# A change to a kernel

A Trainium2 kernel in Tile. Each change is traced through the code before it is run; then its result is given, and at the end why.

## The inputs

From the reference program:

~~~python
D_MODEL = 1024
BATCH = 1
SEQ = 2048
DEPTH = 1
GRID_W = 64
CTX_LEN = 256
D_MIX = D_MODEL
RET_DIM = 64
RET_WIDTH = D_MIX // 2
RET_HEADS = RET_WIDTH // RET_DIM
RWKV_DIM = 64
RWKV_WIDTH = D_MIX - RET_WIDTH
RWKV_HEADS = RWKV_WIDTH // RWKV_DIM
DECAY_LORA = 64
ICLR_LORA = 64
GATE_LORA = 128
CHUNK = 128
CONV_W = 3
N_EXPERTS = 16
EC_CAPACITY = 2
D_EXPERT = D_MODEL
ROPE_BASE = 10000.0
NORM_EPS = 1e-6
RWKV_GN_EPS = 64e-5
RET_COLS = 5 * RET_WIDTH
RWKV_SPLITS = (RWKV_WIDTH, RWKV_WIDTH, RWKV_WIDTH, DECAY_LORA, DECAY_LORA, ICLR_LORA, GATE_LORA, GATE_LORA)
RWKV_COLS = sum(RWKV_SPLITS)
D_IN = RET_COLS + RWKV_COLS
kernel_name = 'hybrid_retention_rwkv7_ecmoe_dit_layer'
_drawn_inputs = setup_inputs
def setup_inputs(seed: int = 0) -> dict:
    key = jax.random.key(seed)
    ks = jax.random.split(key, 24)
    nrm = lambda k, shape, s: s * jax.random.normal(k, shape, jnp.float32)
    L, D, W, E, F = DEPTH, D_MODEL, RWKV_WIDTH, N_EXPERTS, D_EXPERT
    return {
        'x': nrm(ks[0], (BATCH, SEQ, D), 1.0),
        'c': nrm(ks[1], (BATCH, D), 1.0),
        'ctx': nrm(ks[2], (BATCH, CTX_LEN, D), 1.0),
        'c_ctx': nrm(ks[3], (D,), 1.0),
        'w_mod': nrm(ks[4], (L, D, 6 * D), 0.5 * D ** -0.5),
        'b_mod': nrm(ks[5], (L, 6 * D), 0.02),
        'norm_gains': 1.0 + nrm(ks[6], (L, 4, D), 0.1),
        'w_in': nrm(ks[7], (L, D, D_IN), D ** -0.5),
        'rwkv_conv': jnp.array([0.3, 1.0, 0.3], jnp.float32)[None, :, None] + nrm(ks[8], (L, CONV_W, RWKV_COLS), 0.05),
        'rwkv_w0': jnp.linspace(-6.0, -1.0, W, dtype=jnp.float32) + nrm(ks[9], (L, 2, W), 0.1),
        'rwkv_w2': nrm(ks[10], (L, 2, DECAY_LORA, W), 0.5 * DECAY_LORA ** -0.5),
        'rwkv_a0': nrm(ks[11], (L, W), 0.1),
        'rwkv_a2': nrm(ks[12], (L, ICLR_LORA, W), 0.5 * ICLR_LORA ** -0.5),
        'rwkv_g2': nrm(ks[13], (L, 2, GATE_LORA, W), GATE_LORA ** -0.5),
        'rwkv_k_k': 0.85 + nrm(ks[14], (L, W), 0.05),
        'rwkv_k_a': 1.0 + nrm(ks[15], (L, W), 0.05),
        'rwkv_r_k': nrm(ks[16], (L, W), 0.1),
        'rwkv_lnx_w': 1.0 + nrm(ks[17], (L, W), 0.1),
        'rwkv_lnx_b': nrm(ks[18], (L, W), 0.02),
        'w_out': nrm(ks[19], (L, D_MIX, D), D_MIX ** -0.5),
        'w_router': nrm(ks[20], (L, D, E), D ** -0.5),
        'w_gate': nrm(ks[21], (L, E, D, F), D ** -0.5),
        'w_up': nrm(ks[22], (L, E, D, F), D ** -0.5),
        'w_down': nrm(ks[23], (L, E, F, D), F ** -0.5),
    }
def setup_inputs(seed=0):
    import zlib
    import numpy as np
    out = dict(_drawn_inputs(seed))
    spreads = {}
    factors = {'rwkv_lnx_b': 6.423}
    for name, (base, spread) in spreads.items():
        noise = np.random.default_rng([zlib.crc32(name.encode()), seed]).standard_normal(out[name].shape)
        drawn = base * np.exp(spread * noise) if base else spread * noise
        out[name] = __import__('jax').numpy.asarray(drawn.astype(out[name].dtype))
    for name, factor in factors.items():
        out[name] = (out[name] * factor).astype(out[name].dtype)
    return out
~~~

## The kernel

This version passes the check below. Parts that the changes do not touch are left out, as marked.

~~~python
from contextlib import ExitStack
import numpy as np
import concourse.bass as bass
import concourse.tile as tile
from concourse import mybir
from concourse._compat import with_exitstack
F32 = mybir.dt.float32
F32R = mybir.dt.float32r
BF16 = mybir.dt.bfloat16
I32 = mybir.dt.int32
AF = mybir.ActivationFunctionType
OP = mybir.AluOpType
AX = mybir.AxisListType
PSUM = bass.MemoryType.PSUM
D = 1024
T = 2048
TC = 256
HD = 64
W = 512
KT = 8
# ... lines 21 to 27 left out
def constants():
# ... lines 29 to 45 left out
    off = np.concatenate([(j // 16) < (t // 16), (j // 16) > (t // 16)], 1).astype(f)
# ... lines 47 to 65 left out
class K:
    pass
@with_exitstack
def body(ctx: ExitStack, tc, a, out, scratch, stop=None, only=None):
    nc = tc.nc
    g = K()
    consts = ctx.enter_context(tc.tile_pool(name="consts", bufs=1))
    ident = consts.tile([128, 128], F32, name="ident")
# ... lines 74 to 95 left out
        return bass.AP(tensor=ap.tensor, offset=ap.offset, ap=[[0, 128], [1, n]])
# ... lines 97 to 99 left out
    def columns_phase():
        with ExitStack() as es:
# ... lines 102 to 104 left out
            u.wp = es.enter_context(tc.tile_pool(name="uw", bufs=2))
# ... lines 106 to 109 left out
            u.pps = pps = es.enter_context(tc.tile_pool(name="up", bufs=1, space=PSUM))
# ... lines 111 to 123 left out
            for j in range(2):
                wm.append(pool.tile([128, KT, 256], F32, name="wm", bufs=2))
                nc.sync.dma_start(out=wm[j], in_=wv[:, :, 256 * j:256 * j + 256])
            raw = pool.tile([128, 128], F32, name="praw")
# ... lines 128 to 142 left out
            def normed(src, n, rows):
                xt = one.tile([128, D], F32, name="hx", bufs=3)
                for r0, ap in rows:
                    nc.sync.dma_start(out=xt[r0:r0 + ap.shape[0], :], in_=ap)
                junk = one.tile([128, D], BF16, name="hjunk")
                ss = one.tile([128, 1], F32, name="hss", bufs=4)
                nc.scalar.activation(junk[:n], xt[:n], AF.Square, accum_out=ss[:n])
                nc.scalar.activation(ss[:n], ss[:n], AF.Sqrt, scale=1.0 / D, bias=eps1[:n])
                nc.vector.reciprocal(ss[:n], ss[:n])
                nc.vector.tensor_scalar(xt[:n], xt[:n], ss[:n], None, op0=OP.mult)
                return xt
            def turned(tiles, n, k):
                pt = pps.tile([128, 512], F32, name="ht", bufs=2)
                for i, xt in enumerate(tiles):
                    nc.tensor.transpose(pt[:, i * n:(i + 1) * n], xt[:n, 128 * k:128 * k + 128], ident[:n, :n])
                return pt
# ... lines 159 to 177 left out
            def tiles_of(s, t0, m):
                src = ctx_d if s else x_d
                return [normed(src, 128, [(0, src[t0 + j:t0 + j + 128, :])]) for j in range(0, m, 128)]
            def new():
                return (big.tile([128, KT, WIDTH], F32R, name="hi"), big.tile([128, KT, WIDTH], F32R, name="lo"))
# ... lines 183 to 198 left out
            def prepare(segs):
                hi, lo = new()
                edges(segs, hi, lo)
                for s, t0, m, c in steps(segs):
                    xs = tiles_of(s, t0, m)
# ... lines 204 to 215 left out
            hi, lo = new()
            wait = pool.tile([128, KT, 768], F32, name="wait")
            spot = lambda s, t0: 0 if s else 256 + t0
            for s, t0, m, c in steps(PARTS[0]):
                xs = tiles_of(s, t0, m)
                for k in range(KT):
                    o = spot(s, t0)
                    nc.vector.tensor_copy(wait[:, k, o:o + m], turned(xs, 128, k)[:, :m])
            hx = normed(x_d, 4, [(0, x_d[511:513, :]), (2, x_d[1279:1281, :])])
            pt = pps.tile([128, 512], F32, name="pz", bufs=2)
            for j in range(8):
                if j >= 2:
                    wm.append(pool.tile([128, KT, 256], F32, name="wm", bufs=2))
# ... lines 229 to 251 left out
            for s, t0, m, c in steps(PARTS[0]):
                for k in range(KT):
                    o = spot(s, t0)
                    modulated(wait[:, k, o:o + m], k, s, hi[:, k, c:c + m], lo[:, k, c:c + m], m)
# ... lines 256 to 258 left out
            u.tp = es.enter_context(tc.tile_pool(name="ut", bufs=1))
# ... lines 260 to 263 left out
            for i, segs in enumerate(PARTS):
# ... lines 265 to 270 left out
                nxt = []
                u_cols(u, hi, lo, pieces, lambda: nxt.append(prepare(PARTS[i + 1])) if i + 1 < len(PARTS) else None)
                if nxt:
                    hi, lo = nxt[0]
                    mod_rows(u, range(8 * i, 8 * i + 8))
    MK = 2
    def mod_rows(u, pieces):
        for j in pieces:
            cols = slice(2048 + 256 * j, 2048 + 256 * j + 256)
            acc = u.tp.tile([128, 256], F32, name="macc")
# ... lines 281 to 297 left out
    def u_cols(u, hi, lo, pieces, between):
        wp, tp, pps, lnb = u.wp, u.tp, u.pps, u.lnb
# ... lines 300 to 303 left out
        def weights(*cols):
# ... lines 305 to 307 left out
            for k in range(0, KT, 2):
                raw = wp.tile([128, 2, 256], F32, name="wraw", bufs=2)
# ... lines 310 to 338 left out
        tp = sub.enter_context(tc.tile_pool(name="ul", bufs=1, reuse_waits="tile"))
# ... lines 340 to 346 left out
        for pi, (s, t0, n, _) in enumerate(pieces):
# ... lines 348 to 368 left out
        for pi, (s, t0, n, _) in enumerate(pieces):
# ... lines 370 to 383 left out
        tp = sub.enter_context(tc.tile_pool(name="uk", bufs=1, reuse_waits="tile"))
# ... lines 385 to 434 left out
        ps = pps.tile([128, 512], F32, name="pz", bufs=2)
# ... lines 436 to 458 left out
    def in_order(op):
        return lambda *args, **kw: tc.keep_in_program_order(op(*args, **kw))
    mm, turn = in_order(nc.tensor.matmul), in_order(nc.tensor.transpose)
    SLOTS = 14
    RAWS = 3
# ... lines 464 to 469 left out
    def rwkv():
        with ExitStack() as es:
            one = es.enter_context(tc.tile_pool(name="s1", bufs=1))
            pps = es.enter_context(tc.tile_pool(name="sp", bufs=1, space=PSUM))
# ... lines 474 to 481 left out
            Dn, Dt = (one.tile([128, 16, 64], F32, name=n) for n in ("D", "Dt"))
# ... lines 483 to 495 left out
            class Job:
# ... lines 497 to 500 left out
                def loads(self):
                    d, col = self.d, self.col
                    def load(src, x):
                        nc.sync.dma_start(out=x.rearrange("p (h t) -> p h t", h=4),
                                          in_=src[:, :, col:col + NB].rearrange("h p t -> p h t"))
                        return x
# ... lines 507 to 565 left out
                def corners(self, q):
                    d, xp = self.d, self.e[:, 0:512].rearrange("p (t j) -> p t j", j=32)
                    for b2 in range(2):
                        r0 = 64 * q + 32 * b2
                        src = self.ab[r0:r0 + 32, q].rearrange("p m h (y z t) -> p t y z (m h)", y=2, z=2)[:, :, b2]
# ... lines 571 to 623 left out
                def solve(self):
# ... lines 625 to 658 left out
                    for m in self.o2:
                        self.pt[m] = one.tile([128, 2, 4, C], F32, name="ptt", bufs=3)
                        for q in range(2):
                            ps = pps.tile([128, 4, 128], F32, name="pD", bufs=2)[:, :, 0:C]
                            for s in range(4):
                                for hh in range(2):
                                    mm(ps[H[hh], s, :], self.at[H[q], m, s, 64 * hh:64 * hh + 64],
                                       y[m][H[q], 2 * s + hh, :], start=True, stop=True)
                            act.copy(out=self.pt[m][:, q], in_=ps)
                        yield
                def chain(self):
# ... lines 670 to 672 left out
                    for m in self.o2:
                        for q in self.o2:
                            c = 2 * m + q
                            z = Z[d]
                            if z is not None:
                                for h in range(8):
                                    s, hh = h // 2, h % 2
                                    mm(pus[hh][H[q], s, :], self.pt[m][H[hh], q, s, :], z[H[hh], s, :],
# ... lines 681 to 684 left out
                            yield
                            if not (self.last and c == (0 if d else 3)):
                                for h in range(8):
                                    s, hh = h // 2, h % 2
                                    mm(pz[H[hh], s, :], self.bkt[m, q][:, s, 64 * hh:64 * hh + 64],
# ... lines 690 to 698 left out
                            yield
                            if not self.ctx:
                                for h in range(8):
                                    s, hh = h // 2, h % 2
                                    o = pys[hh][H[q], s, :]
                                    mm(o, self.r[H[hh], s, c, :], z[H[hh], s, :], start=True, stop=False)
                                    mm(o, self.rb[m, q][:, h, :], uv[:, q, m, hc(h)], start=False, stop=True)
                                if q == self.o2[1]:
                                    yo = one.tile([128, W], F32, name="yo", bufs=2)
                                    for hh in range(2):
                                        act.copy(out=by_hh(yo)[:, hh], in_=pys[hh])
                                    nc.sync.dma_start(out=self.store[128 * m:128 * m + 128, :], in_=yo)
                            yield
            jobs = []
            for i in range(9):
                for d in range(2):
# ... lines 715 to 720 left out
                    jobs.append(Job(d, col, g.v[t0:t0 + NB, :], y0, i == 0, i == 8))
            def ahead(job):
                r = {i: [] for i in range(20)}
                r[0].append(job.loads)
                r[AT_LOAD] += [job.loads_b, job.decays]
                r[AT_DEC].append(job.decays_b)
                for i, (m, q) in enumerate((m, q) for m in job.o2 for q in job.o2):
                    r[AT_PROD + i].append(lambda m=m, q=q: job.product(m, q))
                for q in range(2):
                    r[AT_DIAG + q].append(lambda q=q: job.corners(q))
                for i in range(3):
                    r[AT_INV + i].append(lambda i=i: job.inverses(5 * i, 5 * i + 5))
                for q in range(2):
                    r[AT_INV + 2 + q].append(lambda q=q: job.off_diagonal(q))
                for i, dst in enumerate((Dn, Dt)):
                    for q in range(2):
                        r.setdefault(AT_SPREAD + i, []).append(lambda dst=dst, q=q: job.spread(dst, q))
# ... lines 738 to 749 left out
            chain = iter(())
            for j, job in enumerate(jobs):
                nxt = ahead(jobs[j + 1]) if j + 1 < len(jobs) else {}
                job.values()
                solve = job.solve()
                for i in range(SLOTS):
                    next(chain, None)
# ... lines 757 to 759 left out
                    next(solve)
# ... lines 761 to 764 left out
                    for f in side.get(SLOTS + i, []) + nxt.get(i, []):
                        f()
                side = nxt
                chain = job.chain()
            for _ in chain:
                fill(F_END)
            for _ in columns:
                pass
    AT_LOAD, AT_DEC, AT_PROD, AT_DIAG, AT_INV, AT_SPREAD = 2, 4, 5, 9, 11, 14
    F_START, F_SLOT, F_CUT, F_END = 6, 7.8, 1, 8
    def ret_columns(es, stage):
        wp = es.enter_context(tc.tile_pool(name="rw", bufs=KT))
        pool = es.enter_context(tc.tile_pool(name="rp", bufs=2))
        pps = es.enter_context(tc.tile_pool(name="rps", bufs=1, space=PSUM))
# ... lines 779 to 792 left out
        def states(i, kx, k, v, S):
            ps = pps.tile([128, 2, 4, HD], F32, name="pr", bufs=1)
            for d in range(2):
                for h in range(8):
                    mm(ps[H[h % 2], d, h // 2, :], (kx, k)[d][:, hc(h)], v[:, hc(h)], start=True, stop=True)
            f = pool.tile([128, W], F32, name="ru")[:, 0:256]
            act.copy(out=f.rearrange("p (s e) -> p s e", e=HD), in_=ps[:, 0])
# ... lines 800 to 809 left out
        def raw_weights(j, k, raw):
            nc.sync.dma_start(out=raw, in_=wv[:, k, W * j:W * j + W])
            return raw
        def weights(raw):
            hi, lo = wp.tile([128, W], F32R, name="rwh"), wp.tile([128, W], F32R, name="rwl")
            act.copy(out=hi, in_=raw)
            vec.tensor_sub(lo, raw, hi.bitcast(F32))
            return hi, lo
# ... lines 818 to 828 left out
        nxt, raws = [], []
        for n, (j, kind, i) in enumerate(todo):
            if nxt:
                w, nxt = nxt, []
# ... lines 833 to 837 left out
            for k in range(KT):
                for z, (x, y) in enumerate(((0, 0), (0, 1), (1, 0))):
                    mm(ps, h[:, x, k, :], w[k][y], start=(k == 0 and z == 0), stop=(k == KT - 1 and z == 2))
                    if k < KT - 1 or z < 2:
                        yield
                if k == 0 and n + 1 < len(todo):
                    ahead = fetch(*todo[n + 1])
                if len(w) < KT:
                    w.append(weights(raws.pop(0)))
                if i == 0 and j < 4 and k:
                    nxt.append(weights(raws.pop(0)))
                lead = k if i == 0 else k - 8 if i == 1 else -9
                if j < 4 and 0 <= lead + RAWS < KT:
                    raws.append(raw_weights(j + 1, lead + RAWS, pool.tile([128, W], F32, name="rwr", bufs=RAWS)))
# ... lines 852 to 865 left out
            yield True
            if kind == "v":
                back = states(i, kx, kt, u, back)
                yield True
# ... lines 870 to 873 left out
    g.x1, g.h2 = scratch("s_x1", [T, D]), scratch("s_h2", [T, D])
    NT = T // 128
    late = ctx.enter_context(tc.tile_pool(name="late", bufs=1))
    logits = late.tile([128, NT, 16], F32, name="logits")
    def out_phase():
        with ExitStack() as es:
            one = es.enter_context(tc.tile_pool(name="o1", bufs=1))
            two = es.enter_context(tc.tile_pool(name="o2", bufs=2))
            pps = es.enter_context(tc.tile_pool(name="op", bufs=1, space=PSUM))
# ... lines 883 to 893 left out
            rows = {n: one.tile([128, D], F32, name="row_" + n) for n in ("gt", "sh2", "sc2")}
            lnw = one.tile([128, W], F32, name="lnw")
            wr = one.tile([128, KT, 16], F32, name="wr")
            wh = one.tile([128, KT, D], F32R, name="woh")
            wl = one.tile([128, KT, D], F32R, name="wol")
            def weights():
                nc.scalar.dma_start(out=wr, in_=a["w_router"].rearrange("l (k p) e -> p (l k) e", p=128))
                wo = a["w_out"].rearrange("l (k p) n -> p (l k) n", p=128)
                for k in range(KT):
                    raw = one.tile([128, D], F32, name=("xt", "h2", "hT")[k % 3])
                    nc.scalar.dma_start(out=raw, in_=wo[:, k, :])
                    nc.scalar.copy(out=wh[:, k, :], in_=raw)
                    nc.vector.tensor_sub(wl[:, k, :], raw, wh[:, k, :].bitcast(F32))
                for i, (name, src) in enumerate((("gt", g.mod[0:1, :]), ("sh2", g.mod[1:2, :]), ("sc2", g.mod[2:3, :]))):
                    nc.scalar.dma_start(out=rows[name], in_=bcast(src, D))
                gain = one.tile([128, D], F32, name="xt")
                nc.scalar.dma_start(out=gain, in_=bcast(gains[1:2, :], D))
                nc.gpsimd.tensor_mul(rows["gt"], rows["gt"], gain)
                gain = one.tile([128, D], F32, name="h2")
                nc.scalar.dma_start(out=gain, in_=bcast(gains[2:3, :], D))
                nc.vector.scalar_tensor_tensor(rows["sc2"], rows["sc2"], 1.0, gain, op0=OP.add, op1=OP.mult)
# ... lines 915 to 918 left out
            def head_norm(x, eps):
                sq = one.tile([128, 2, W], F32, name="sq")
                nc.scalar.activation(sq, x, AF.Square)
                ss = two.tile([128, 16], F32, name="ss")
                nc.vector.tensor_reduce(ss, h16(sq), axis=AX.X, op=OP.add)
                rstd(ss, 1.0 / HD, eps)
                nc.vector.tensor_mul(h16(x), h16(x), ss[:, :, None].to_broadcast([128, 16, HD]))
            def advance(S, i):
                f = two.tile([128, 4, HD], F32, name="kvf")
# ... lines 928 to 935 left out
            class Chunk:
                def __init__(self, i):
                    self.i, self.r = i, slice(128 * i, 128 * i + 128)
                def turns(self):
# ... lines 940 to 942 left out
                    for j, n in enumerate(("qT", "kT")):
                        ps = pps.tile([128, 4, 128], F32, name="pt", bufs=2)
                        for s in range(4):
                            turn(ps[:, s, :], u[:, W * j + 128 * s:W * j + 128 * s + 128], ident)
                        t = one.tile([128, 4, 128], F32, name=n)
                        nc.scalar.copy(out=t, in_=ps)
                        self.T.append(t)
                def scores(self):
                    qT, kT = self.T
                    self.qds = two.tile([128, 2, 4, 128], F32, name="qds")
# ... lines 953 to 955 left out
                    for hh in range(2):
                        ps = pps.tile([128, 4, 128], F32, name="pt", bufs=2)
                        for s in range(4):
                            mm(ps[:, s, :], kT[H[hh], s, :], qT[H[hh], s, :], start=True, stop=True)
                        self.sm.append(one.tile([128, 2, 4, 128], F32, name="sm", bufs=4))
                        nc.vector.tensor_mul(self.sm[hh], ps[:, None].to_broadcast([128, 2, 4, 128]), rm[:, :, hh])
                def loads(self):
                    r = self.r
                    u = two.tile([128, 3 * W], F32, name="vg")
                    nc.sync.dma_start(out=u, in_=g.ret[r, 2 * W:])
                    Sb = two.tile([128, 4, HD], F32, name="Sb")
                    nc.sync.dma_start(out=Sb.rearrange("p s e -> p (s e)"), in_=g.rb[self.i])
                    ys = two.tile([128, 2, W], F32, name="ys")
# ... lines 969 to 976 left out
                def outputs(self, d, Sf):
                    u, Sb, yr = *self.parts[:2], self.yr
                    S = Sb if d else Sf
                    py = pps.tile([128, 2, 512], F32, name="py", bufs=1)
                    pyv = py[:, :, 0:256].rearrange("p z (s d) -> p z s d", d=HD)
                    for s in range(4):
                        for hh in range(2):
                            for th in range(2):
                                o = pyv[H[th], hh, s, :]
                                ts = slice(64 * th, 64 * th + 64)
                                mm(o, self.qds[H[hh], d, s, ts], S[H[hh], s, :], start=True, stop=False)
                                mm(o, self.sm[hh][:, d, s, ts], u[:, hc(2 * s + hh)], start=False, stop=True)
                    nc.scalar.copy(out=yr[:, d, :].rearrange("p (s z d) -> p z s d", z=2, d=HD), in_=pyv)
                def gated(self):
                    u, Sb, ys, bon, gs = self.parts
                    yr = self.yr
                    self.lat = lat = one.tile([128, D], F32, name="lat")
# ... lines 994 to 1001 left out
                def split(self):
                    self.lh = lh = one.tile([128, KT, 128], F32R, name="lh")
                    self.ll = ll = one.tile([128, KT, 128], F32R, name="ll")
                    for j in range(2):
                        ps = pps.tile([128, 4, 128], F32, name="pb", bufs=2)
                        for s in range(4):
                            turn(ps[:, s, :], self.lat[:, 512 * j + 128 * s:512 * j + 128 * s + 128], ident)
                        js = slice(4 * j, 4 * j + 4)
                        nc.scalar.copy(out=lh[:, js], in_=ps)
                        nc.vector.tensor_sub(ll[:, js], ps, lh[:, js].bitcast(F32))
                def mix(self, j):
                    if j == 0:
                        self.pm = pps.tile([128, 2, 512], F32, name="pm", bufs=1)
                    for k in range(KT):
                        for z, (x, w) in enumerate(((self.lh, wh), (self.lh, wl), (self.ll, wh))):
                            mm(self.pm[:, j, :], x[:, k, :], w[:, k, 512 * j:512 * j + 512],
                               start=(k == 0 and z == 0), stop=(k == KT - 1 and z == 2))
                def norms(self):
                    xt = one.tile([128, D], F32, name="xt")
                    nc.sync.dma_start(out=xt, in_=x_d[self.r, :])
                    pmf = self.pm.rearrange("p j n -> p (j n)")
                    junk = one.tile([128, D], BF16, name="junk")
                    self.t = t = one.tile([128, D], F32, name="h2")
                    ss = two.tile([128, 1], F32, name="s1_")
                    nc.scalar.activation(junk, pmf, AF.Square, accum_out=ss)
                    rstd(ss, 1.0 / D, eps1)
                    nc.vector.scalar_tensor_tensor(t, pmf, ss, rows["gt"], op0=OP.mult, op1=OP.mult)
                    nc.vector.tensor_add(xt, xt, t)
                    nc.scalar.dma_start(out=g.x1[self.r, :], in_=xt)
                    ss = two.tile([128, 1], F32, name="s2_")
                    nc.scalar.activation(junk, xt, AF.Square, accum_out=ss)
                    rstd(ss, 1.0 / D, eps1)
                    nc.vector.scalar_tensor_tensor(t, xt, ss, rows["sc2"], op0=OP.mult, op1=OP.mult)
                    nc.gpsimd.tensor_add(t, t, rows["sh2"])
                    nc.scalar.dma_start(out=g.h2[self.r, :], in_=t)
                def route(self):
                    hT = one.tile([128, KT, 128], F32, name="hT")
                    for j in range(2):
                        ps = pps.tile([128, 4, 128], F32, name="pb", bufs=2)
                        for s in range(4):
                            turn(ps[:, s, :], self.t[:, 512 * j + 128 * s:512 * j + 128 * s + 128], ident)
                        nc.scalar.copy(out=hT[:, 4 * j:4 * j + 4], in_=ps)
                    pl = pps.tile([128, 16], F32, name="pb", bufs=2)
                    for k in range(KT):
                        mm(pl, hT[:, k, :], wr[:, k, :], start=(k == 0), stop=(k == KT - 1))
                    nc.vector.tensor_copy(logits[:, self.i, :], pl)
            ch = [Chunk(i) for i in range(NT)]
            on = lambda i: 0 <= i < NT
            for i in range(-2, NT + 1):
# ... lines 1051 to 1075 left out
                    weights()
    if only != "m":
        out_phase()
    else:
        d_ = scratch("s_logits", [128, NT * 16])
        nc.sync.dma_start(out=logits.rearrange("p t e -> p (t e)"), in_=d_)
    if stop == "o":
        d_ = scratch("s_logits", [128, NT * 16])
        nc.sync.dma_start(out=d_, in_=logits.rearrange("p t e -> p (t e)"))
        return
# ... lines 1086 to 1092 stand in the diff
            aux = keep.tile([128, E_, NT, 5], BF16, name="aux")
# ... lines 1094 to 1100 stand in the diff
                top = one.tile([128, 257], F32, name="top")
                nc.sync.dma_start(out=top, in_=a["c_top"])
                same, before, part = top[:, 0:128], top[:, 128:256], top[:, 256:257]
                ex = one.tile([128, NT, E_], F32, name="ex")
                red = one.tile([128, NT], F32, name="red")
                b16 = lambda x: x[:, :, None].to_broadcast([128, NT, E_])
                nc.vector.tensor_reduce(red, logits, axis=AX.X, op=OP.max)
                nc.vector.tensor_sub(ex, logits, b16(red))
                nc.scalar.activation(ex, ex, AF.Exp)
                nc.vector.tensor_reduce(red, ex, axis=AX.X, op=OP.add)
                nc.vector.reciprocal(red, red)
                nc.vector.tensor_mul(ex, ex, b16(red))
                row = one.tile([16, T], F32, name="row")
                for j in range(4):
                    ps = pps.tile([16, 4, 128], F32, name="pr", bufs=2)
                    for i in range(4):
                        nc.tensor.transpose(ps[:, i, :], ex[:, 4 * j + i, :], ident)
                    nc.scalar.copy(out=row[:, 512 * j:512 * j + 512], in_=ps.rearrange("p i t -> p (i t)"))
                G = one.tile([128, 256], F32, name="G")
# ... lines 1120 to 1125 stand in the diff
                    nc.vector.tensor_copy(aux[:, :, :, 2 + j], rest)
                    if j < 2:
                        nc.vector.tensor_sub(rest, rest, aux[:, :, :, 2 + j])
                nc.vector.tensor_copy(aux[:, :, :, 0], part[:, :, None].to_broadcast([128, E_, NT]))
                for i in range(NT):
                    nc.gpsimd.memset(aux[:, :, i, 1], float(i))
                nc.gpsimd.iota(slots, pattern=[[1, CAP]], base=1, channel_multiplier=0,
# ... lines 1133 to 1139 stand in the diff
                for bit in range(28, -1, -2):
                    tr = one.tile([128, 3], I32, name="trial", bufs=2)
# ... lines 1142 to 1147 stand in the diff
                    nc.tensor.matmul(ps, same, cnt, start=True, stop=True)
                    if bit:
                        nc.vector.tensor_scalar(bits, bits, 2, None, op0=OP.logical_shift_right)
                    ok = one.tile([128, 3], I32, name="ok", bufs=2)
                    nc.vector.tensor_scalar(ok, ps, float(CAP), None, op0=OP.is_ge)
                    for i in range(3):
                        nc.vector.copy_predicated(thr, ok[:, i:i + 1], tr[:, i:i + 1])
                th = thr.bitcast(F32)
                gt = one.tile([128, 256], F32, name="gt")
                eq = one.tile([128, 256], F32, name="eq")
                n = one.tile([128, 2], F32, name="n")
                nc.vector.tensor_scalar(gt, G, th, 0.0, op0=OP.is_gt, op1=OP.add, accum_out=n[:, 0:1])
                nc.vector.tensor_scalar(eq, G, th, 0.0, op0=OP.is_equal, op1=OP.add, accum_out=n[:, 1:2])
# ... lines 1161 to 1164 left out
                nc.vector.tensor_scalar(need, ps[:, 0:1], -1.0, float(CAP), op0=OP.mult, op1=OP.add)
# ... lines 1166 to 1169 left out
                nc.vector.tensor_tensor_scan(cum, ones, eq, 0.0, OP.mult, OP.add)
                nc.vector.tensor_scalar(cum, cum, need, None, op0=OP.is_le)
# ... lines 1172 to 1174 left out
                nc.vector.tensor_tensor_scan(cum, ones, sel, 0.0, OP.mult, OP.add)
# ... lines 1176 to 1179 left out
                nc.vector.scalar_tensor_tensor(sel, cum, offs, sel, op0=OP.add, op1=OP.mult)
                for j in range(2):
                    ps = pps.tile([128, 128], F32, name="pr", bufs=2)
                    nc.tensor.transpose(ps, sel[:, 128 * j:128 * j + 128], ident)
                    nc.vector.tensor_copy(pos[:, j, :], ps)
            experts(es, aux, pos, slots, first, take)
    def weights(es):
        wp = es.enter_context(tc.tile_pool(name="ew", bufs=3))
        hp_ = es.enter_context(tc.tile_pool(name="eh", bufs=5))
        gate_w = a["w_gate"].rearrange("l e (k p) f -> p (l e) k f", p=128)
        up_w = a["w_up"].rearrange("l e (k p) f -> p (l e) k f", p=128)
        down_w = a["w_down"].rearrange("l e (k p) d -> p (l e) k d", p=128)
        def sources():
            for e in range(E_):
                for j in range(4):
                    for w in (gate_w, up_w):
                        yield w[:, e, :, 256 * j:256 * j + 256], KT
# ... lines 1197 to 1207 stand in the diff
                s = slice(1024 * i, 1024 * i + 1024)
                nc.scalar.copy(out=h[:, s], in_=raw[:, s])
                engine.tensor_sub(l[:, s], raw[:, s], h[:, s].bitcast(F32))
            return v(h), v(l)
        return take
    def experts(es, aux, pos, slots, first, take):
# ... lines 1214 to 1284 stand in the diff
                wg, wu = split(), split()
                for i in range(2):
                    fs = slice(128 * i, 128 * i + 128)
                    pg = pps.tile([128, CAP], F32, name="pg", bufs=2)
                    for k in range(KT):
                        passes(pg, [w[:, k, fs] for w in wg], (st.hi[:, k, :], st.lo[:, k, :]), k == 0, k == KT - 1)
                    sg = two.tile([128, CAP], F32, name="sg")
                    nc.scalar.activation(sg, pg, AF.Silu)
                    pu = pps.tile([128, CAP], F32, name="pu", bufs=2)
                    for k in range(KT):
                        passes(pu, [w[:, k, fs] for w in wu], (st.hi[:, k, :], st.lo[:, k, :]), k == 0, k == KT - 1)
                    nc.vector.tensor_mul(sg, sg, pu)
# ... lines 1297 to 1304 stand in the diff
                for i in range(2):
                    f = 2 * j + i
                    for t in range(2):
# ... lines 1308 to 1337 stand in the diff
       "w_gate", "w_up", "w_down"]
_OUTS = [((1, 2048, 1024), 'float32')]
def kernel(**inputs):
    import concourse.bacc as _bacc
    from concourse.bass_utils import run_bass_kernel_spmd as _run
    nc = _bacc.Bacc("TRN2", target_bir_lowering=False, num_devices=1)
    arrays, args = {}, {}
    for name in INS:
        arr = np.ascontiguousarray(inputs[name])
# ... lines 1347 to 1355 left out
    with tile.TileContext(nc) as tc:
        body(tc, args, out.rearrange("b t d -> (b t) d"),
             lambda name, shape, dt=F32: tc.dram_tile(list(shape), dt, name=name))
    r = _run(nc, [arrays], core_ids=[0])
    return r.results[0]["out_0_dram"]
~~~

## The check

Each version is built for the chip and then run in the instruction-level simulator with its race detector on. The run must end, and the outputs must be finite and agree with the reference within bounds. A version can fail by a data race, a semaphore race, a deadlock, NaN or inf, wrong values, a read of memory that it has not written, or a refusal by the build. The simulator fills memory that was never written with NaN and refuses most reads of bytes that still belong to an earlier tile. Tile gives a tile its slot at its first write; tiles of one tag take their slots in the order in which the code first writes them, while other ready work may be reordered; a deadlock over slots is found when the kernel is built.

## Change 1, to the kernel above

~~~diff
--- before.py
+++ after.py
@@ -1086,7 +1086,7 @@
     g.acc = scratch("s_acc", [T, D])
     E_ = 16
     CAP = 256
-    LAST = 3
+    LAST = 4
     def moe_phase():
         with ExitStack() as es:
             keep = es.enter_context(tc.tile_pool(name="mk", bufs=1))
@@ -1094,7 +1094,6 @@
             pos = keep.tile([128, 2, 128], F32, name="pos")
             slots = keep.tile([128, CAP], BF16, name="slots")
             take = weights(es)
-            first = [take(nc.gpsimd) for _ in range(5)]
             with tc.tile_pool(name="tk", bufs=1) as one, tc.tile_pool(name="tkp", bufs=1, space=PSUM) as pps:
                 z = one.tile([128, D], F32, name="zero")
                 nc.gpsimd.memset(z, 0.0)
@@ -1120,6 +1119,7 @@
                 nc.sync.dma_start(out=G, in_=row.rearrange("p (s t) -> p s t", s=8))
                 nc.sync.dma_start(out=g.acc.rearrange("(i p) d -> p i d", p=128),
                                   in_=z[:, None, :].to_broadcast([128, NT, D]))
+                first = [take(nc.gpsimd, load=in_order(nc.sync.dma_start)) for _ in range(5)]
                 rest = one.tile([128, E_, NT], F32, name="rest")
                 nc.vector.tensor_copy(rest, ex.rearrange("p t e -> p e t"))
                 for j in range(3):
@@ -1133,7 +1133,6 @@
                                allow_small_or_imprecise_dtypes=True)
                 thr = one.tile([128, 1], I32, name="thr")
                 nc.vector.memset(thr, 0)
-                junk = one.tile([128, 256], F32, name="tjunk")
                 bits = one.tile([128, 3], I32, name="bits")
                 for i in range(3):
                     nc.vector.memset(bits[:, i:i + 1], (i + 1) << 28)
@@ -1142,6 +1141,7 @@
                     nc.vector.tensor_tensor(tr, bits, thr.to_broadcast([128, 3]), op=OP.bitwise_or)
                     cnt = one.tile([128, 3], F32, name="cnt", bufs=2)
                     for i in range(3):
+                        junk = one.tile([128, 256], BF16, name="tjunk", bufs=3)
                         nc.vector.tensor_scalar(junk, G, tr[:, i:i + 1].bitcast(F32), 0.0, op0=OP.is_ge, op1=OP.add,
                                                 accum_out=cnt[:, i:i + 1])
                     ps = pps.tile([128, 3], F32, name="pc", bufs=2)
@@ -1197,11 +1197,11 @@
                 for j in range(4):
                     yield down_w[:, e, 2 * j:2 * j + 2, :], 2
         left = sources()
-        def take(engine):
+        def take(engine, load=nc.sync.dma_start):
             src, n = next(left)
             v = lambda x: x.rearrange("p (a b) -> p a b", a=n)
             raw = wp.tile([128, 2048], F32, name="ewr")
-            nc.sync.dma_start(out=v(raw), in_=src)
+            load(out=v(raw), in_=src)
             h = hp_.tile([128, 2048], F32R, name="ewh")
             l = hp_.tile([128, 2048], F32R, name="ewl")
             for i in range(2):
@@ -1214,71 +1214,86 @@
         two = es.enter_context(tc.tile_pool(name="e2", bufs=2))
         pps = es.enter_context(tc.tile_pool(name="ep", bufs=1, space=PSUM))
         split = lambda: first.pop(0) if first else take(nc.vector)
-        def choose(e):
-            st = K()
+        def marks(e):
             oh = two.tile([128, NT, CAP], BF16, name="oh", bufs=1)
             for i in range(NT):
                 nc.vector.tensor_scalar(oh[:, i, :], slots, pos[:, i % 2, 8 * e + i // 2:8 * e + i // 2 + 1], None,
                                         op0=OP.is_equal)
-            st.idx, st.gate, xs = [], [], []
+            return oh
+        def gather(ap, idx, name):
+            x = two.tile([128, D], F32, name=name, bufs=3 if name[0] == "f" else 2)
+            nc.gpsimd.indirect_dma_start(out=x, out_offset=None, in_=ap,
+                                         in_offset=bass.IndirectOffsetOnAxis(ap=idx[:, :1], axis=0))
+            return x
+        def scatter(ap, idx, x, **kw):
+            nc.gpsimd.indirect_dma_start(out=ap, out_offset=bass.IndirectOffsetOnAxis(ap=idx[:, :1], axis=0),
+                                         in_=x, in_offset=None, **kw)
+        def chosen():
+            st = K()
+            st.idx, st.gate, st.x = [], [], []
             st.hi = two.tile([128, KT, CAP], F32R, name="xh")
             st.lo = two.tile([128, KT, CAP], F32R, name="xl")
-            for j in range(2):
-                ps = pps.tile([128, 256], F32, name="pg", bufs=2)
-                for i in range(NT):
-                    nc.tensor.matmul(ps[:, 0:5], oh[:, i, 128 * j:128 * j + 128], aux[:, e, i, :],
-                                     start=(i == 0), stop=(i == NT - 1))
-                p5 = two.tile([128, 5], F32, name="p5")
-                nc.vector.tensor_copy(p5, ps[:, 0:5])
-                own = f"_{e}" if e >= E_ - LAST else ""
-                idx = two.tile([128, 1], I32, name=f"idx{j}{own}", bufs=1 if own else 2)
-                nc.vector.scalar_tensor_tensor(idx, p5[:, 1:2], 128.0, p5[:, 0:1], op0=OP.mult, op1=OP.add)
-                xr = two.tile([128, D], F32, name="xr")
-                nc.gpsimd.indirect_dma_start(out=xr, out_offset=None, in_=g.h2,
-                                             in_offset=bass.IndirectOffsetOnAxis(ap=idx[:, :1], axis=0))
-                gate = two.tile([128, 1], F32, name=f"gate{j}")
-                nc.vector.tensor_add(gate, p5[:, 2:3], p5[:, 3:4])
-                nc.vector.tensor_add(gate, gate, p5[:, 4:5])
-                st.idx.append(idx)
-                st.gate.append(gate)
-                xs.append(xr)
-            for j in range(2):
-                for k in range(0, KT, 2):
-                    ps = pps.tile([128, 2, 128], F32, name="pg", bufs=2)
-                    for i in range(2):
-                        nc.tensor.transpose(ps[:, i, :], xs[j][:, 128 * (k + i):128 * (k + i) + 128], ident)
-                    h = st.hi[:, k:k + 2, 128 * j:128 * j + 128]
-                    nc.scalar.copy(out=h, in_=ps)
-                    nc.vector.tensor_sub(st.lo[:, k:k + 2, 128 * j:128 * j + 128], ps, h.bitcast(F32))
             return st
+        def choose(st, e, oh, j):
+            ps = pps.tile([128, 256], F32, name="pg", bufs=2)
+            for i in range(NT):
+                mm(ps[:, 0:5], oh[:, i, 128 * j:128 * j + 128], aux[:, e, i, :], start=(i == 0), stop=(i == NT - 1))
+            p5 = two.tile([128, 5], F32, name="p5")
+            nc.vector.tensor_copy(p5, ps[:, 0:5])
+            idx = two.tile([128, 1], I32, name=f"idx{j}")
+            nc.vector.scalar_tensor_tensor(idx, p5[:, 1:2], 128.0, p5[:, 0:1], op0=OP.mult, op1=OP.add)
+            st.x.append(gather(g.h2, idx, "xr"))
+            gate = two.tile([128, 1], F32, name=f"gate{j}")
+            nc.vector.tensor_add(gate, p5[:, 2:3], p5[:, 3:4])
+            nc.vector.tensor_add(gate, gate, p5[:, 4:5])
+            st.idx.append(idx)
+            st.gate.append(gate)
+        def turned(st, j, *ks):
+            for k in ks:
+                ps = pps.tile([128, 2, 128], F32, name="pg", bufs=2)
+                for i in range(2):
+                    turn(ps[:, i, :], st.x[j][:, 128 * (k + i):128 * (k + i) + 128], ident)
+                h = st.hi[:, k:k + 2, 128 * j:128 * j + 128]
+                nc.scalar.copy(out=h, in_=ps)
+                nc.vector.tensor_sub(st.lo[:, k:k + 2, 128 * j:128 * j + 128], ps, h.bitcast(F32))
         def passes(ps, x, y, first, last):
             for z, (p, q) in enumerate(((x[0], y[0]), (x[0], y[1]), (x[1], y[0]))):
-                nc.tensor.matmul(ps, p, q, start=first and z == 0, stop=last and z == 2)
+                mm(ps, p, q, start=first and z == 0, stop=last and z == 2)
         gt2 = two.tile([128, D], F32, name="gt2", bufs=1)
         nc.sync.dma_start(out=gt2, in_=bcast(g.mod[3:4, :], D))
-        def normed(y, x):
+        def normed(y, x, engine):
             junk = two.tile([128, D], BF16, name="fj", bufs=1)
             ss = two.tile([128, 1], F32, name="fs")
             nc.scalar.activation(junk, y, AF.Square, accum_out=ss)
             nc.scalar.activation(ss, ss, AF.Sqrt, scale=1.0 / D, bias=eps1)
             nc.vector.reciprocal(ss, ss)
             nc.vector.scalar_tensor_tensor(y, y, ss, gt2, op0=OP.mult, op1=OP.mult)
-            nc.gpsimd.tensor_add(y, y, x)
-        def whole():
-            for i in range(NT):
+            engine.tensor_add(y, y, x)
+        loaded, normal, left = [], [], list(range(NT))
+        def whole(more):
+            for r, y in normal:
+                nc.sync.dma_start(out=out[r, :], in_=y)
+            normal.clear()
+            for r, y, x in loaded:
+                normed(y, x, nc.gpsimd)
+                normal.append((r, y))
+            loaded.clear()
+            if more and left:
+                i = left.pop(0)
                 r = slice(128 * i, 128 * i + 128)
-                y, x = (two.tile([128, D], F32, name=n) for n in ("fy", "fx"))
+                y, x = (two.tile([128, D], F32, name=n, bufs=3) for n in ("fy", "fx"))
                 nc.sync.dma_start(out=y, in_=g.acc[r, :])
                 nc.sync.dma_start(out=x, in_=g.x1[r, :])
-                normed(y, x)
-                yield
-                nc.sync.dma_start(out=out[r, :], in_=y)
-        every = iter(())
-        redo = []
-        st = choose(0)
+                loaded.append((r, y, x))
+        oh = marks(0)
+        st = chosen()
+        for j in range(2):
+            choose(st, 0, oh, j)
+        for j in range(2):
+            turned(st, j, 0, 2, 4, 6)
         for e in range(E_):
-            if e == E_ - LAST:
-                every = whole()
+            late = e >= E_ - LAST
+            nxt = chosen() if e + 1 < E_ else None
             hh = two.tile([128, KT, CAP], F32R, name="hh", bufs=1)
             hl = two.tile([128, KT, CAP], F32R, name="hl", bufs=1)
             for j in range(4):
@@ -1297,8 +1312,12 @@
                     f = 2 * j + i
                     nc.scalar.copy(out=hh[:, f, :], in_=sg)
                     nc.vector.tensor_sub(hl[:, f, :], sg, hh[:, f, :].bitcast(F32))
-                next(every, None)
-            nxt = choose(e + 1) if e + 1 < E_ else None
+                    if j == 2 and nxt:
+                        choose(nxt, e + 1, oh, i)
+                if j == 1 and e + 1 < E_:
+                    oh = marks(e + 1)
+                if late:
+                    whole(True)
             po = [pps.tile([128, 512], F32, name=f"po{i}", bufs=1) for i in range(4)]
             for j in range(4):
                 wd = split()
@@ -1308,30 +1327,33 @@
                         x = [h[:, f, 128 * t:128 * t + 128] for h in (hh, hl)]
                         for d in range(2):
                             passes(po[2 * t + d], x, [w[:, i, 512 * d:512 * d + 512] for w in wd], f == 0, f == KT - 1)
-                if j % 2:
-                    next(every, None)
+                    for n in ((f,), (6, 7), ())[max(f - 5, 0)] if nxt else ():
+                        turned(nxt, n // 4, 2 * (n % 4))
+                if late and j < 2:
+                    whole(False)
+                if late and j == 1:
+                    old = [gather(g.acc, idx, "fy") for idx in st.idx]
+                    x1 = [gather(g.x1, idx, "fx") for idx in st.idx]
             for t in range(2):
-                y = two.tile([128, D], F32, name="ye")
+                y = old[t] if late else two.tile([128, D], F32, name="fy", bufs=3)
                 for d in range(2):
-                    nc.vector.tensor_scalar(y[:, 512 * d:512 * d + 512], po[2 * t + d], st.gate[t], None, op0=OP.mult)
-                nc.gpsimd.indirect_dma_start(out=g.acc, out_offset=bass.IndirectOffsetOnAxis(ap=st.idx[t][:, :1], axis=0),
-                                             in_=y, in_offset=None, compute_op=OP.add)
-                if e >= E_ - LAST:
-                    redo.append(st.idx[t])
+                    o, p = y[:, 512 * d:512 * d + 512], po[2 * t + d]
+                    if late:
+                        nc.vector.scalar_tensor_tensor(o, p, st.gate[t], o, op0=OP.mult, op1=OP.add)
+                    else:
+                        nc.vector.tensor_scalar(o, p, st.gate[t], None, op0=OP.mult)
+                if not late:
+                    scatter(g.acc, st.idx[t], y, compute_op=OP.add)
+                    continue
+                if nxt:
+                    scatter(g.acc, st.idx[t], y)
+                normed(y, x1[t], nc.vector)
+                scatter(out, st.idx[t], y)
             if not e:
-                gpf = two.tile([128, D], F32, name="fy")
+                gpf = two.tile([128, D], F32, name="fy", bufs=3)
                 nc.sync.dma_start(out=gpf, in_=bcast(gains[3:4, :], D))
                 nc.gpsimd.tensor_mul(gt2, gt2, gpf)
             st = nxt
-        for _ in every:
-            pass
-        for idx in redo:
-            y, x = (two.tile([128, D], F32, name=n) for n in ("fy", "fx"))
-            off = bass.IndirectOffsetOnAxis(ap=idx[:, :1], axis=0)
-            nc.gpsimd.indirect_dma_start(out=x, out_offset=None, in_=g.x1, in_offset=off)
-            nc.gpsimd.indirect_dma_start(out=y, out_offset=None, in_=g.acc, in_offset=off)
-            normed(y, x)
-            nc.gpsimd.indirect_dma_start(out=out, out_offset=off, in_=y, in_offset=None)
     moe_phase()
 INS = ["x", "c", "ctx", "c_ctx", "w_mod", "b_mod", "norm_gains", "w_in", "rwkv_conv", "rwkv_w0", "rwkv_w2", "rwkv_a0",
        "rwkv_a2", "rwkv_g2", "rwkv_k_k", "rwkv_k_a", "rwkv_r_k", "rwkv_lnx_w", "rwkv_lnx_b", "w_out", "w_router",
~~~

### Trace

1. The diff in its order.
 - `LAST` 3 → 4.
 - The five early `take` calls move below the zero fill of `g.acc`, with loads wrapped in `in_order`. Tags ewr, ewh, ewl.
 - `tjunk` becomes BF16, three slots, one tile per count.
 - `take` gains `load`.
 - `choose` splits into `marks` (oh), `chosen` (xh, xl), `choose` (pg, p5, idx, xr, gate) and `turned` (pg, xh, xl). Matmuls and transposes go through `mm`, `turn`.
 - `gather`, `scatter` helpers; fy, fx get three slots; tag `ye` and the per-expert idx tags go.
 - `whole` becomes a three-stage function over `loaded`, `normal`, `left`.
 - Late experts gather old `g.acc` rows, add, scatter plainly, normalise, scatter to `out`. The final `redo` loop goes.

2. Early weights. `take` runs five times: ewr has 3 slots, ewh and ewl 5 each. Trip 4 needs the ewr slot of trip 1, freed by that trip's `nc.scalar.copy` and `engine.tensor_sub`, both earlier in code. In experts, e=0 pops two at j=0, two at j=1, one at j=2; the sixth take needs the ewh slot read by j=0's matmuls, already issued. `wp` and `hp_` were opened by `take = weights(es)` before `tk`, so nothing outlives its pool. Could the kept order form a cycle? Each load depends only on earlier instructions, so code order is itself a valid order. What `keep_in_program_order` accepts for a DMA is not printed; its wrapper is generic.

3. `tjunk` as BF16. Output values are 0.0 or 1.0, exact in BF16; `accum_out=cnt[:, i:i + 1]` is F32, with counts at most 256. Does a narrow main output break a rule? The operand is in SBUF, and the accumulator that matters stays F32. `hjunk` shows a BF16 main output with an F32 accumulator on the scalar engine, not the vector one, so a builder check on this is a small remaining doubt. Whether the omitted lines near 1161 use `junk` cannot be seen; the printed lines after the loop write `gt` and `eq`.

4. Space. `ye` (2 × 4 KiB) goes; fy and fx each add one 4 KiB slot: 24 KiB before, 24 KiB after. The own-idx tiles fall away. In `tk`, junk goes from 1024 to 1536 bytes, while `e2` is opened only by `experts`. Whether `tk` had 512 bytes to spare cannot be formed in full; the printed `tk` tiles (zero 4 KiB, row 8 KiB and several of about 1 KiB) are far below the roughly 90 KiB of `e2` that replaces them.

5. PSUM: po0–po3 four banks, pg two, pu two: eight, unchanged. `turned` in the down loop uses pg, a separate bank from the open po groups, so no start flag of a transpose clears their bits. `choose` at j=2 takes a pg tile after the pg of that i was read by Silu; its 16 matmuls form one closed group.

6. Who writes what before its read. e=0: `marks(0)`, two `choose`, then `turned(st, j, 0, 2, 4, 6)` for both j fills all of hi and lo. In expert e: j=1 `marks(e+1)` overwrites oh (one slot), whose readers were e−1's j=2 matmuls; j=2, i=0 and 1 choose columns 0 and 1. Down loop: f=0..5 gives n=f; f=6 gives (6, 7); f=7 gives (). n=0..7 maps to halves 0 and 1 with k=0, 2, 4, 6: complete. At e=15, `nxt` is None and all three are skipped; e=15's own set was made in e=14.

7. Slots. idx and gate, two per tag: live are e's and e+1's; e+2's appear in e+1, after e's last scatter. xr, two slots for two halves: e+1's gathers come after e's transposes, which ran in e−1's down loop. xh and xl: nxt's first write falls in e's down loop, on the slot of e−1, whose gate and up matmuls have ended. PE order is program order here, and none of these waits looks forward.

8. fy and fx, three slots. At e=12: whole(True) call 0 loads tile 0; call 1 normalises 0, loads 1; call 2 stores 0, normalises 1, loads 2; call 3 stores 1, normalises 2, loads 3, which reuses tile 0's slot, stored in call 2. Down j=0: store 2, normalise 3; j=1: store 3. Then `old` takes two fy, x1 two fx. All are free after `scatter(out, ...)`, before e=13's loads need them. Every release precedes its request in the code, so no deadlock.

9. Are all rows covered? Late experts are 12..15, four `whole(True)` each: 16 tiles, NT=16. Each expert's two `whole(False)` calls empty both lists, including at e=15.

10. Is the value right in every row? A tile loaded in expert e holds contributions of experts below e, since e−1's scatter to `g.acc` comes earlier in code. Take a row of tile 1 chosen by 12 and 14. The direct store lacks both. Expert 12 gathers old, adds, writes acc, then writes out after the direct store. Expert 14 gathers acc with 12 inside and rewrites out. Right. A row of tile 10 (loaded in e=14) chosen by 12 only: out is scattered at 12, then overwritten in 14 from acc that already has 12: right. At e=15 the acc write is skipped, and no reader remains.

11. Within one expert, both halves gather old before the first scatter. Could half 1 be stale? The 256 slots of an expert are distinct tokens (the selection fixes exactly CAP), so halves never share a row.

12. DRAM order. The Trainium skill says two DMAs on one queue are not ordered without a completion wait. The direct store to `out[r, :]` on sync and the gpsimd scatter overlap, as do acc's gather, plain scatter and `whole` loads. Tile records accesses by access pattern; an indirect operand is passed as all of `g.acc` or `out`, so overlap with any row slice makes a dependency and a semaphore. The former code already needed direct store → scatter; the reverse direction is the same record. In `normed`, y is rewritten while the acc scatter may read it: a tracked SBUF write after read.

13. Operand legality. `scalar_tensor_tensor(o, p, st.gate[t], o, ...)`: one PSUM input, one SBUF; the skill allows at most one PSUM tensor. gpsimd's add in `whole` touches SBUF only. `gt2` is scaled at e=0, before any `normed`. The local `late` and `left` shadow nothing that `experts` needs.

14. Weighing. No certain fault was met. The riskiest new access is the interleaving of scatters to `out` with later row stores; it is closed by `scatter(g.acc, st.idx[t], y)` under `if nxt`, which makes later loads complete, and by tracked dependencies on `out`. Left over are builder checks on the BF16 junk output and on a kept DMA. The forecast is a pass.

Verdict before the run: it passes the check (chance of passing: 82 in 100).

### Result

The version passed the check.

## Why change 1 passed

A near version was refused by the build:

~~~text
ValueError: Not enough space for pool "e2" with 104.375 kb per partition, max_allocated=0 in MemoryType.SB. There was 97.90625 kb per partition left
  Pool allocated at kernel.py:1214
  line 1379, in kernel: body(tc, args, out.rearrange("b t d -> (b t) d"),
~~~

From that version to this one:

~~~diff
--- before.py
+++ after.py
@@ -1095,5 +1095,4 @@
             slots = keep.tile([128, CAP], BF16, name="slots")
             take = weights(es)
-            first = [take(nc.gpsimd) for _ in range(5)]
             with tc.tile_pool(name="tk", bufs=1) as one, tc.tile_pool(name="tkp", bufs=1, space=PSUM) as pps:
                 z = one.tile([128, D], F32, name="zero")
@@ -1121,4 +1120,5 @@
                 nc.sync.dma_start(out=g.acc.rearrange("(i p) d -> p i d", p=128),
                                   in_=z[:, None, :].to_broadcast([128, NT, D]))
+                first = [take(nc.gpsimd, load=in_order(nc.sync.dma_start)) for _ in range(5)]
                 rest = one.tile([128, E_, NT], F32, name="rest")
                 nc.vector.tensor_copy(rest, ex.rearrange("p t e -> p e t"))
@@ -1134,5 +1134,4 @@
                 thr = one.tile([128, 1], I32, name="thr")
                 nc.vector.memset(thr, 0)
-                junk = one.tile([128, 256], F32, name="tjunk")
                 bits = one.tile([128, 3], I32, name="bits")
                 for i in range(3):
@@ -1143,4 +1142,5 @@
                     cnt = one.tile([128, 3], F32, name="cnt", bufs=2)
                     for i in range(3):
+                        junk = one.tile([128, 256], BF16, name="tjunk", bufs=3)
                         nc.vector.tensor_scalar(junk, G, tr[:, i:i + 1].bitcast(F32), 0.0, op0=OP.is_ge, op1=OP.add,
                                                 accum_out=cnt[:, i:i + 1])
@@ -1198,9 +1198,9 @@
                     yield down_w[:, e, 2 * j:2 * j + 2, :], 2
         left = sources()
-        def take(engine):
+        def take(engine, load=nc.sync.dma_start):
             src, n = next(left)
             v = lambda x: x.rearrange("p (a b) -> p a b", a=n)
             raw = wp.tile([128, 2048], F32, name="ewr")
-            nc.sync.dma_start(out=v(raw), in_=src)
+            load(out=v(raw), in_=src)
             h = hp_.tile([128, 2048], F32R, name="ewh")
             l = hp_.tile([128, 2048], F32R, name="ewl")
@@ -1336,5 +1336,5 @@
                     x1 = [gather(g.x1, idx, "fx") for idx in st.idx]
             for t in range(2):
-                y = old[t] if late else two.tile([128, D], F32, name="ye")
+                y = old[t] if late else two.tile([128, D], F32, name="fy", bufs=3)
                 for d in range(2):
                     o, p = y[:, 512 * d:512 * d + 512], po[2 * t + d]
~~~

The tightest SBUF space that the change touches is that of pool `e2`. The change widens `fy` and `fx` from two slots to three, 8 KiB more per partition. What pays for it is `y = old[t] if late else two.tile([128, D], F32, name="fy", bufs=3)`: the expert output reuses the `fy` tag, so `ye` (2 × 4 KiB) vanishes.

The near version kept `name="ye"` beside the widened tags. Its message gives 104.375 kb needed against 97.90625 kb left, 6.46875 too much. Dropping `ye` leaves 96.375, which fits with 1.53125 to spare. The printed tiles agree: `oh` 8, `xh`/`xl` 32, `xr` 8, `gt2` 4, `fj` 2, `hh`/`hl` 16, `sg` 2, `fy`/`fx` 24, that is 96 KiB, plus small tiles. The other differing hunks do not add tiles to `e2`.

The rule, that tiles sharing a name share `bufs` slots and a pool must fit what is left, comes from the message and the code. Values hold because `scatter(g.acc, st.idx[t], y)` under `if nxt` comes before the next expert's loads.

The trace in hindsight. Step 4 decided it: 24 KiB before and 24 KiB after recounts correctly (six 4 KiB slots each time), and the removed own-`idx` tiles only shrink `e2`. One figure there is false: "the roughly 90 KiB of `e2`" is 96.375 KiB, with 1.53125 KiB to spare; the trace never added this total, though its before-and-after comparison holds.

Steps 2 and 12 rested on how the builder handles a kept DMA and indirect operands, which is not printed. Step 3 left open unseen uses of `junk`, and step 11 leaned on partly hidden selection lines. The run settles the build's acceptance of the BF16 `tjunk` and kept loads, and the checker's ordering of `g.acc` and `out`; a chip run was not run.

To carry over. When a change adds slots to a large tag, total the pool's tags before and after and find the tag removed to pay for it; here one leftover two-slot tag of 4 KiB tiles was enough for the build to refuse the pool.
